# A change to a kernel

A Trainium2 kernel in Tile for eight cores. Each change is traced through the code before it is run; then its result is given, and at the end why.

## The inputs

From the reference program:

~~~python
D_MODEL = 1024
BATCH = 1
SEQ = 512
DEPTH = 1
SSM_HEADS = 16
SSM_HEAD_DIM = 64
SSM_WIDTH = SSM_HEADS * SSM_HEAD_DIM
SSM_GROUPS = 2
SSM_STATE = 128
SSM_CONV = 4
SSM_CHUNK = 256
SSM_CONV_WIDTH = SSM_WIDTH + 2 * SSM_GROUPS * SSM_STATE
MLA_HEADS = 8
MLA_Q_RANK = 384
MLA_KV_RANK = 256
MLA_NOPE_DIM = 128
MLA_ROPE_DIM = 64
MLA_V_DIM = 128
MLA_WIDTH = MLA_HEADS * MLA_V_DIM
MIX_WIDTH = SSM_WIDTH + MLA_WIDTH
ATTN_BLOCK = 128
ROPE_THETA = 10000.0
IN_SPLITS = (SSM_WIDTH, SSM_CONV_WIDTH, SSM_HEADS, MLA_Q_RANK, MLA_KV_RANK, MLA_ROPE_DIM)
IN_WIDTH = sum(IN_SPLITS)
PEER_HEADS = 8
PEER_N_KEYS = 128
PEER_N_EXPERTS = PEER_N_KEYS ** 2
PEER_HALF_DIM = 128
PEER_TOPK = 16
PEER_TOKEN_BLOCK = 128
DEEPNORM_ALPHA = (2.0 * DEPTH) ** 0.25
DEEPNORM_BETA = (8.0 * DEPTH) ** -0.25
NORM_EPS = 1e-5
kernel_name = 'hybrid_ssd_mla_peer_block'
~~~

The reference program's inputs, by name, type and shape, before any split over the cores:

~~~text
x: bfloat16 [1, 512, 1024]
ln_in_g: bfloat16 [1024]
ln_in_b: bfloat16 [1024]
w_in: bfloat16 [1, 1024, 3280]
conv_w: bfloat16 [1, 4, 1536]
conv_b: bfloat16 [1, 1536]
dt_bias: bfloat16 [1, 16]
a_log: bfloat16 [1, 16]
d_skip: bfloat16 [1, 16]
ssm_norm_g: bfloat16 [1, 1024]
q_norm_g: bfloat16 [1, 384]
w_q_b: bfloat16 [1, 384, 1536]
kv_norm_g: bfloat16 [1, 256]
w_kv_b: bfloat16 [1, 256, 2048]
w_out: bfloat16 [1, 2048, 1024]
ln_mix_g: bfloat16 [1, 1024]
ln_mix_b: bfloat16 [1, 1024]
w_query: bfloat16 [1, 1024, 2048]
sub_keys: bfloat16 [1, 8, 2, 128, 128]
u_table: bfloat16 [1, 16384, 1024]
v_table: bfloat16 [1, 16384, 1024]
ln_ffn_g: bfloat16 [1, 1024]
ln_ffn_b: bfloat16 [1, 1024]
~~~

## The kernel

This version passes the check below. Parts that the changes do not touch are left out, as marked.

~~~python
import numpy as np
from concourse import mybir
import concourse.bass as bass
from concourse.libnrt import PhysicalAddress, get_dma_mask_from_physical, logical_to_physical_core_id
AL = mybir.AluOpType
AF = mybir.ActivationFunctionType
F32, F16, BF, I32 = mybir.dt.float32, mybir.dt.float16, mybir.dt.bfloat16, mybir.dt.int32
X = mybir.AxisListType.X
G8 = [list(range(8))]
ALPHA = 2.0 ** 0.25
EPS = 1e-5
def input_shard_spec():
    ax = ("core_a", "core_b", "hbm")
    return {
        "x": (None, ax, None), "u_table": (None, ax, None), "v_table": (None, ax, None),
        "w_q_b": (None, None, ax), "w_kv_b": (None, None, ax),
        "a_log": (None, ax), "d_skip": (None, ax),
        "w_query": (None, None, ax), "sub_keys": (None, ax, None, None, None),
    }
def tables():
    import ml_dtypes
    f16 = np.zeros((128, 520), np.float16)
# ... lines 23 to 32 left out
    f32[:, 128:256] = np.broadcast_to(np.arange(128, dtype=np.int32)[None, :], (128, 128)).view(np.float32)
    half = 32
    inv = (10000.0 ** (-np.arange(half, dtype=np.float64) / half))
    ang = np.arange(512, dtype=np.float64)[None, :] * inv[:, None]
    cs = np.concatenate([np.cos(ang), np.cos(ang), -np.sin(ang), np.sin(ang)], 0).astype(np.float16)
    it = np.repeat(np.arange(128, dtype=np.float16), 16)
    it = np.broadcast_to(it[None, :], (128, 2048)).copy()
    bf = np.zeros((128, 512), np.float32)
    bf[:, 0:128] = p == f
# ... lines 42 to 51 left out
def kernel(tc, ins, outs):
    nc = tc.nc
    V_, S_, T_, P_ = nc.vector, nc.scalar, nc.tensor, nc.gpsimd
# ... lines 55 to 64 left out
    with tc.sbuf_pool(name="big", bufs=1) as pool, tc.sbuf_pool(name="sm", bufs=1) as sm, \
            tc.psum_pool(name="ps", bufs=1) as psp:
        def T(name, shape, dt, off):
            return pool.tile(shape, dt, name=name, offset=off)
        def ps(shape=(128, 512), dt=F32, tag="m"):
            return psp.tile(list(shape), dt, name="ps_" + tag, tag=tag, bufs={"m": 4, "pj": 3, "s": 1}[tag])
        xt = T("xt", [64, 1024], BF, 40960)
        ht = T("ht", [64, 1024], F16, 43008)
        hx = [T(f"hx{h}", [128, 8, 256], F16, 57344 + 4096 * h) for h in range(2)]
        wm = T("wm", [128, 8, 512], BF, 65536)
        wl = T("wl", [128, 8, 720], BF, 73728)
        UT = T("UT", [128, 8, 8, 256], BF, 0)
        Wo = T("Wo", [128, 16, 1024], BF, 86016)
        C0 = 118784
        c16 = sm.tile([128, 520], F16, name="c16t")
        c32 = sm.tile([128, 256], F32, name="c32t")
        rows = sm.tile([13, 128], BF, name="rows")
        rowc = sm.tile([8, 128], BF, name="rowc")
        cbr = sm.tile([128, 256], BF, name="cbr")
        half = sm.tile([128, 512], BF, name="half")
        rowa = sm.tile([16, 128], BF, name="rowa")
        rowb = sm.tile([16, 128], BF, name="rowb")
        hd = sm.tile([80, 4], BF, name="hd")
        selt = sm.tile([128, 66], F16, name="selt")
        skn = sm.tile([128, 2, 128], BF, name="skn")
        subkT = sm.tile([128, 256], BF, name="subkT")
        Wq = T("Wq", [128, 8, 256], BF, 78848)
        cbf = sm.tile([128, 256], BF, name="cbft")
        ones = sm.tile([128, 128], BF, name="ones")
        onek = sm.tile([128, 128], BF, name="onek")
        lnt = [sm.tile([128, 256], BF, name=f"ln{b}") for b in range(2)]
        wqb = T("wqb", [128, 3, 256], BF, 32768)
        wkb = T("wkb", [128, 2, 256], BF, 34304)
        cst = T("cst", [128, 512], F16, 35328)
        cso = sm.tile([128, 64], F16, name="cso")
        idb = sm.tile([128, 128], BF, name="idb")
        S_.dma_start(out=c16[:, 0:128], in_=d16[:, 0:128])
        w_in = i_["w_in"][0].rearrange("(k p) n -> p k n", p=128)
        nc.sync.dma_start(out=xt[:], in_=i_["x"][0])
        S_.dma_start(out=rowa[0:8, :], in_=i_["ln_in_g"].rearrange("(k p) -> k p", p=128))
# ... lines 105 to 115 left out
        aex = sm.tile([2, 1], F32, name="aex")
        P_.dma_start(out=hd[0:2, 1:2], in_=i_["a_log"].rearrange("o h -> h o"))
        P_.dma_start(out=rows[5:13, :], in_=i_["ssm_norm_g"].rearrange("o (k p) -> (o k) p", p=128))
        def load_wm(j, o):
            nc.sync.dma_start(out=wm[:, :, j * 128:(j + 1) * 128], in_=w_in[:, :, bass.ds(o, 128)])
        nc.sync.dma_start(out=cso[:], in_=dcs[:, bass.ds(pid * 64, 64)])
        load_wm(1, obc + 1024)
# ... lines 123 to 126 left out
        def gate(dst, src):
            V_.tensor_copy(dst, src)
# ... lines 129 to 132 left out
        def load_2(src):
            gate(wm[0:1, 0, 0:1], src[:, 0:1])
            load_wm(0, pid * 128 + 1024)
        def load_3(src):
            gate(wqb[0:1, 0, 0:1], src)
            nc.sync.dma_start(out=wqb[:, :, 0:192], in_=wq_)
            nc.sync.dma_start(out=wkb[:], in_=i_["w_kv_b"][0].rearrange("(k p) n -> p k n", p=128))
            nc.sync.dma_start(out=cst[:], in_=dcs[:, :])
            nc.sync.dma_start(out=cbf[:], in_=dbf[:, 256:512])
            nc.sync.dma_start(out=c16[:, 128:520], in_=d16[:, 128:520])
            load_wm(3, pid * 128)
        def load_4(src):
            gate(Wo[0:1, 8, 0:1], src)
            for a, b in ((8, 12), (12, 16), (0, 4), (4, 6)):
                nc.sync.dma_start(out=Wo[:, a:b, :], in_=wo[:, a:b, :])
            for j, n in enumerate(["ln_mix_g", "ln_mix_b"]):
                nc.sync.dma_start(out=rowb[8 * j:8 * j + 8, :], in_=i_[n].rearrange("o (k p) -> (o k) p", p=128))
        def load_5():
            for b, n in enumerate("gb"):
                for q in range(4):
                    nc.sync.dma_start(out=lnt[b][q * 32:(q + 1) * 32, :],
                                      in_=i_[f"ln_ffn_{n}"][0, q * 256:(q + 1) * 256].partition_broadcast(32))
        def load_u(ks):
            for i in ks:
                nc.sync.dma_start_transpose(out=UT[:, i], in_=u[i])
        id16, mask01 = c16[:, 0:128], c16[:, 128:256]
        idbf, onesbf, mnb = idb[:], ones[:], cbf[:, 0:128]
        pav, iot = c32[:, 0:128], c32[:, 128:256].bitcast(I32)
        selB, s4, selh = c16[0:66, 256:512], c16[0:66, 512:516], cbf[0:66, 128:256]
        NOS = mybir.DependencyInfo(mybir.DependencyClass.NoSync, mybir.DependencyReason.DATA)
        def table_after(name, *insts):
            t = S_.preload_act_table_set(name)
            for inst in insts:
                tc.add_manual_dep(t.ins, inst.ins.name, NOS, reason="table set")
        eps = sm.tile([128, 4], F32, name="eps")
# ... lines 168 to 171 left out
        def rsq_pool(dst, var):
            P_.tensor_scalar(out=dst, in0=var, scalar1=EPS, scalar2=None, op0=AL.add)
            P_.tensor_tensor(out=dst, in0=dst, in1=eps[:, 2:3], op=AL.pow)
        def rsq_act(dst, var, scale=1.0):
            S_.activation(dst, var, AF.Ln, bias=eps[:, 0:1], scale=scale)
            S_.activation(dst, dst, AF.Exp, scale=-0.5)
        def exch(pairs, kind):
            with tc.collective(replica_groups=G8, shared_outs=[d[:] for d, _, _ in pairs], sems=1) as cc:
                inc = 0
                for d, s, pat in pairs:
                    inc += cc.remote_dma_broadcast_einops(d[:], s, remote_sem=cc.sems[0], **{kind: pat})
                cc.wait_inc(cc.sems[0], inc, acquire=[d[:] for d, _, _ in pairs])
        def exch2(pairs, kind):
            with tc.collective(replica_groups=G8, shared_outs=[d[:] for d, _, _ in pairs], sems=len(pairs)) as cc:
                incs = [cc.remote_dma_broadcast_einops(d[:], a, remote_sem=cc.sems[n], **{kind: pat})
                        for n, (d, a, pat) in enumerate(pairs)]
                for n, (d, a, pat) in enumerate(pairs):
                    cc.wait_inc(cc.sems[n], incs[n], acquire=[d[:]])
# ... lines 190 to 194 left out
        D0 = L1 + 13312
        ah = T("ah", [66, 512], F16, D0 + 6144)
        st = sm.tile([64, 2, 6], F32, name="st")
        mv = sm.tile([64, 4], F32, name="mv")
        hdf = sm.tile([80, 4], F32, name="hdf")
        aneg = sm.tile([2, 1], F32, name="aneg")
        hTo = sm.tile([128, 8, 64], F16, name="hTo")
# ... lines 202 to 217 left out
        rt = T("rt", [64, 2, 512], F16, L1 + 5120)
        dv, dm = [T(n, [2, 512], F32, D0 + 2048 * i) for i, n in enumerate(["dv", "dm"])]
        acu = T("acu", [2, 512], F32, D0 + 7168)
        dec = T("dec", [128, 2, 1280], F16, A0 + 4096)
        M = T("M", [128, 2, 1280], F16, A0 + 9216)
        cbT = T("cbT", [128, 1280], F16, C0 + 10368)
        xdt = T("xdt", [128, 8, 64], F16, C0 + 12928)
        yS = T("yS", [128, 512], F16, C0 + 13952)
        yf = T("yf", [128, 512], F16, C0 + 14976)
        Pm = T("Pm", [128, 4, 512], F16, D0 + 17408)
        PT = T("PT", [128, 4, 512], F16, A0)
        yM = T("yM", [128, 512], F16, L1 + 9216)
        th = [T(f"th{k}", [128, 512], F32, D0 + 9216 + 2048 * k) for k in range(4)]
        sz = T("sz", [128, 512], F16, C0 + 9344)
        vec = sm.tile([128, 13], F32, name="vec")
        vecc = sm.tile([128, 8], F32, name="vecc")
        veca = sm.tile([128, 16], F32, name="veca")
        vecb = sm.tile([128, 16], F32, name="vecb")
        gbm = sm.tile([128, 2, 8, 64], F16, name="gbm")
        gS = sm.tile([128, 8, 64], F16, name="gS")
        ho = sm.tile([128, 8, 64], F16, name="ho")
        acT = sm.tile([128, 20], F32, name="acT")
        nac = sm.tile([128, 8], F32, name="nac")
        stat = sm.tile([128, 4, 4], F32, name="stat")
        SC = 192.0 ** -0.5
        off = [0, 512, 1024, 896]
        hk = lambda k: hx[k // 4][:, :, (k % 4) * 64:(k % 4 + 1) * 64]
        lk = lambda j: lg[:, :, j * 64:(j + 1) * 64]
        def rope(o, dst, tmp, cs):
            V_.tensor_tensor(out=tmp[:, 0, :], in0=o[0:64, :], in1=cs[0:64, :], op=AL.mult)
            V_.tensor_tensor(out=tmp[:, 1, :], in0=o[64:128, :], in1=cs[64:128, :], op=AL.mult)
            V_.tensor_tensor(out=dst[0:64, :], in0=tmp[:, 0, :], in1=tmp[:, 1, :], op=AL.add)
        ET = mybir.EngineType
        with tc.manual_schedule(engines={ET.PE, ET.DVE, ET.Activation, ET.SP}):
            grp_pe, half_v, half_s = T_.partition_id() // 4, (V_.partition_id() % 2) * 256, (S_.partition_id() % 2) * 256
            wps = ps(tag="s")
            for i in range(8):
                T_.matmul(wps[:], warm[:, 0:128], warm[:], start=True, stop=True)
            V_.bn_stats(st[:, 0, :], xt[:, 0:512])
            V_.tensor_copy(idb[:], id16)
            V_.bn_stats(st[:, 1, :], xt[:, 512:1024])
            V_.bn_aggr(mv[:, 0:2], st[:])
            S_.activation(mv[:, 2:3], mv[:, 1:2], AF.Ln, bias=eps[0:64, 0:1])
            S_.activation(mv[:, 2:3], mv[:, 2:3], AF.Exp, scale=-0.5)
            for b in range(2):
                V_.tensor_scalar(out=ht[:, b * 512:(b + 1) * 512], in0=xt[:, b * 512:(b + 1) * 512], scalar1=mv[:, 0:1],
                                 scalar2=mv[:, 2:3], op0=AL.subtract, op1=AL.mult)
            pt = [ps((128, 256), F16) for h in range(2)]
            for k in range(8):
                T_.transpose(pt[k // 4][:, (k % 4) * 64:(k % 4 + 1) * 64], ht[:, k * 128:(k + 1) * 128], id16[0:64, 0:64])
            rbf = ps((128, 16), BF)
            T_.transpose(rbf[:], rowa[:], idbf[0:16, 0:16])
            V_.tensor_copy(veca[:], rbf[:])
            for i in range(4):
                T_.matmul(wps[:], warm[:, 0:128], warm[:], start=True, stop=True)
            for k in range(8):
                if k < 4:
                    V_.tensor_scalar(out=hTo[:, k, :], in0=pt[0][:, k * 64:(k + 1) * 64], scalar1=veca[:, k:k + 1],
                                     scalar2=veca[:, 8 + k:9 + k], op0=AL.mult, op1=AL.add)
                else:
                    S_.activation(hTo[:, k, :], pt[1][:, (k - 4) * 64:(k - 3) * 64], AF.Identity, bias=veca[:, 8 + k:9 + k],
                                  scale=veca[:, k:k + 1])
            blk = tc.collective(replica_groups=G8, shared_outs=[hx[0][:], hx[1][:], lg[:], bcr[:], rM[:], rS[:]], sems=6)
            cc = blk.__enter__()
            incs = [cc.remote_dma_broadcast_einops(hx[h][:], hTo[:, 4 * h:4 * h + 4].rearrange("p d t -> p (d t)"),
                                                   remote_sem=cc.sems[h], repeat="R p f -> S p R f") for h in range(2)]
            for h in range(2):
                cc.wait_inc(cc.sems[h], incs[h], acquire=[hx[h][:]])
            load_2(hTo[0:1, 7, 0:3])
            V_.memset(lo[64:128, 5, :], 0.0)
            V_.memset(ones[:], 1.0)
            V_.memset(half[:], 0.5)
            V_.memset(onek[:], 1.0 / 1024)
            V_.memset(qp[64:128, :], 0.0)
            V_.memset(dm[:], 1.0)
            V_.memset(ah[:], 0.0)
            pl, pk, pt5 = ps((128, 3, 64)), ps((128, 2, 64)), ps((128, 64), tag="pj")
            for (c, r0, m) in ((656, 0, 64), (0, 64, 16)):
                for k in range(8):
                    T_.matmul(pt5[r0:r0 + m, :], wl[:, k, c:c + m], hTo[:, k, :], start=(k == 0), stop=(k == 7))
            for j in range(5):
                for k in range(8):
                    T_.matmul((pl[:, j, :] if j < 3 else pk[:, j - 3, :]), wl[:, k, 16 + j * 128:144 + j * 128], hTo[:, k, :], start=(k == 0), stop=(k == 7))
            V_.tensor_copy(hdf[64:80, 0:1], hd[64:80, 0:1])
            D_ = slice(64, 80)
            V_.tensor_scalar(out=dq[0][D_], in0=pt5[D_, :], scalar1=hdf[D_, 0:1], scalar2=None, op0=AL.add)
            S_.activation(dq[1][D_], dq[0][D_], AF.Abs)
            V_.tensor_tensor(out=kt[:, 0, :], in0=pt5[0:64, :], in1=cso[0:64, :], op=AL.mult)
            V_.tensor_tensor(out=kt[0:32, 1, :], in0=pt5[32:64, :], in1=cso[96:128, :], op=AL.mult)
            V_.tensor_tensor(out=kt[32:64, 1, :], in0=pt5[0:32, :], in1=cso[64:96, :], op=AL.mult)
            V_.tensor_tensor(out=lo[0:64, 5, :], in0=kt[:, 0, :], in1=kt[:, 1, :], op=AL.subtract)
            rbf = ps((128, 13), BF)
            T_.transpose(rbf[:], rows[:], idbf[0:13, 0:13])
            V_.tensor_copy(vec[:], rbf[:])
            rbf = ps((128, 8), BF)
            T_.transpose(rbf[:], rowc[:], idbf[0:8, 0:8])
            V_.tensor_scalar(out=vecc[:], in0=rbf[:], scalar1=0.5, scalar2=None, op0=AL.mult)
            for j in range(4, 8):
                V_.tensor_scalar(out=diag[:, j, :], in0=id16, scalar1=vecc[:, j:j + 1], scalar2=None, op0=AL.mult)
            S_.activation(dq[1][D_], dq[1][D_], AF.Exp, scale=-1.0)
            S_.activation(sql[:, 0:3], pl[:, 0:3, :], AF.Square, scale=384.0 ** -0.5)
            S_.activation(sql[:, 3:5], pk[:], AF.Square, scale=256.0 ** -0.5)
            V_.tensor_tensor(out=lo[:, 0:3], in0=pl[:], in1=vec[:, 0:3].unsqueeze(2).to_broadcast([128, 3, 64]), op=AL.mult)
            V_.tensor_tensor(out=lo[:, 3:5], in0=pk[:], in1=vec[:, 3:5].unsqueeze(2).to_broadcast([128, 2, 64]), op=AL.mult)
            pss = ps((128, 2, 64))
            for g, (a, b) in enumerate([(0, 3), (3, 5)]):
                for k in range(a, b):
                    T_.matmul(pss[:, g, :], onesbf, sql[:, k, :], start=(k == a), stop=(k == b - 1))
            S_.activation(rl[:], pss[:], AF.Ln, bias=eps[:, 0:1])
            S_.activation(dq[1][D_], dq[1][D_], AF.Ln, bias=eps[D_, 1:2])
            S_.activation(rl[:], rl[:], AF.Exp, scale=-0.5)
            V_.scalar_tensor_tensor(out=dq[2][D_], in0=dq[0][D_], scalar=0.0, in1=dq[1][D_], op0=AL.max, op1=AL.add)
            V_.tensor_copy(lo[D_, 5, :], dq[2][D_])
            V_.tensor_tensor(out=lo[96:112, 5, :], in0=dq[2][D_], in1=lo[D_, 5, :], op=AL.subtract)
            V_.tensor_tensor(out=lo[:, 0:3], in0=lo[:, 0:3], in1=rl[:, 0:1, :].to_broadcast([128, 3, 64]), op=AL.mult)
            V_.tensor_tensor(out=lo[:, 3:5], in0=lo[:, 3:5], in1=rl[:, 1:2, :].to_broadcast([128, 2, 64]), op=AL.mult)
            inc = cc.remote_dma_broadcast_einops(lg[:], lo[:].rearrange("p j t -> p (j t)"), remote_sem=cc.sems[2],
                                                 repeat="R p f -> S p R f")
            load_3(lo[0:1, 4, 0:1])
            S_.activation(aex[:], hd[0:2, 1:2], AF.Exp)
            S_.preload_act_table_set("exp_and_others")
            conv = {}
            def conv_in(j, cp, mid=None):
                o = ps(tag="pj")
                for k in range(8):
                    if k == 6 and mid:
                        mid()
                    T_.matmul(o[:], wm[:, k, j * 128:(j + 1) * 128], hk(k), start=(k == 0), stop=(k == 7))
                uu = T(f"u{j}", [128, 528], F16, C0 + j * 1056)
                V_.memset(uu[:, 0:3], 0.0)
                cp(uu[:, 3:515], o[:])
                conv[j] = uu
            def conv_taps(j, tag):
                o = ps(tag=tag)
                for t in range(4):
                    T_.matmul(o[:], diag[:, j * 4 + t, :], conv[j][:, t:t + 512], start=(t == 0), stop=False)
                T_.matmul(o[:], cbr[:, j * 128:(j + 1) * 128], half[:], start=False, stop=True)
                return o
            conv_in(1, S_.copy)
            obcp = conv_taps(1, "pj")
            S_.activation(th[1][:, 0:256], obcp[:, bass.ds(half_s, 256)], AF.Tanh)
            for j in range(4):
                V_.tensor_scalar(out=diag[:, j, :], in0=id16, scalar1=vecc[:, j:j + 1], scalar2=None, op0=AL.mult)
            V_.scalar_tensor_tensor(out=bco[:], in0=th[1][:, 0:256], scalar=1.0, in1=obcp[:, bass.ds(half_v, 256)], op0=AL.add, op1=AL.mult)
            inc3 = cc.remote_dma_broadcast_einops(bcr[:], bco[:], remote_sem=cc.sems[3], repeat="R p f -> S p R f")
            cc.wait_inc(cc.sems[2], inc, acquire=[lg[:]])
            cc.wait_inc(cc.sems[3], inc3, acquire=[bcr[:]])
            load_4(bco[0:1, 0:1])
            V_.tensor_copy(wqb[:, :, 192:224], wqb[:, :, 160:192])
            V_.tensor_copy(wqb[:, :, 224:256], wqb[:, :, 128:160])
            pd = ps((66, 512))
            conv_in(0, S_.copy, lambda: T_.matmul(pd[:], selt[:], lk(5), start=True, stop=True))
            V_.tensor_tensor_scan(acu[:], dm[:], pd[0:2, :], 0.0, AL.mult, AL.add)
            S_.copy(ah[64:66, :], pd[64:66, :])
            oq = ps()
            for k in range(3):
                T_.matmul(oq[:], wqb[:, k, 128:256], lk(k), start=(k == 0), stop=(k == 2))
            rope(oq, qp, rt, cst)
            okn = ps()
            for k in range(2):
                T_.matmul(okn[:], wkb[:, k, 0:128], lk(3 + k), start=(k == 0), stop=(k == 1))
            S_.copy(kn[:], okn[:])
            oqn = ps()
            for k in range(3):
                T_.matmul(oqn[:], wqb[:, k, 0:128], lk(k), start=(k == 0), stop=(k == 2))
            S_.copy(qn[:], oqn[:])
            ov = ps(tag="m")
            for R in range(8):
                for k in range(2):
                    T_.matmul(ov[(R % 2) * 64:(R % 2 + 1) * 64, (R // 2) * 128:(R // 2 + 1) * 128],
                              lg[:, R, (3 + k) * 64:(4 + k) * 64], wkb[:, k, 128:256], start=(k == 0), stop=(k == 1))
            S_.copy(Vt[:], ov[:].rearrange("p (a b) -> p a b", b=128))
            seg = {}
            def seg_in(e, js, tag):
                o = ps(tag=tag)
                c = 0
                for j in js:
                    w = 512 - 128 * j
                    T_.matmul(o[:, c:c + w], selB[:, e * 128:(e + 1) * 128], ah[:, j * 128:512], start=True, stop=False,
                              skip_group_check=True)
                    T_.matmul(o[:, c:c + 128], mnb, idbf, start=False, stop=True, skip_group_check=True)
                    seg[e, j] = o[:, c:c + w]
                    c += w
            def decay(e, j):
                w = 512 - 128 * j
                S_.activation(dec[:, e, off[j]:off[j] + w], seg[e, j], AF.Exp, bias=nac[:, 2 * j + e:2 * j + e + 1])
            sco = {}
            def scores(i, tag):
                w = 128 * (i + 1)
                o = sco[i] = ps(tag=tag)
                sl = slice(i * 128, (i + 1) * 128)
                T_.matmul(o[:, 0:w], qn[:, sl], kn[:, 0:w], start=True, stop=False)
                T_.matmul(o[:, i * 128:w], idbf, mnb, start=False, stop=True, skip_group_check=True)
                T_.matmul(o[:, 0:w], qp[:, sl], lg[:, 0:2 * i + 2, 320:384], start=False, stop=True)
                V_.tensor_reduce(out=stat[:, i, 0:1], in_=o[:, 0:w], axis=X, op=AL.max)
                V_.tensor_scalar(out=stat[:, i, 1:2], in0=stat[:, i, 0:1], scalar1=-SC, scalar2=None, op0=AL.mult)
            def softmax(i):
                w = 128 * (i + 1)
                S_.activation(Pm[:, i, 0:w], sco[i][:, 0:w], AF.Exp, bias=stat[:, i, 1:2], scale=SC, accum_out=stat[:, i, 2:3])
            def normal(i):
                w = 128 * (i + 1)
                V_.reciprocal(stat[:, i, 3:4], stat[:, i, 2:3])
                V_.tensor_scalar(out=Pm[:, i, 0:w], in0=Pm[:, i, 0:w], scalar1=stat[:, i, 3:4], scalar2=None, op0=AL.mult)
            bcf, g1k = bcr[:].rearrange("p r t -> p (r t)"), grp_pe * 1024
            def cbm(js, tag):
                o = ps(tag=tag)
                c = 0
                for j in js:
                    w = 512 - 128 * j
                    T_.matmul(o[:, c:c + w], bcf[:, bass.ds(g1k + j * 128, 128)], bcf[:, bass.ds(g1k + 512 + j * 128, w)], start=True, stop=True,
                              skip_group_check=True)
                    c += w
                return o[:, 0:c]
            def mul(e, a, src):
                b = a + src.shape[-1]
                V_.tensor_tensor(out=M[:, e, a:b], in0=dec[:, e, a:b], in1=src, op=AL.mult)
            V_.tensor_scalar(out=ah[0:2, :], in0=acu[:], scalar1=aex[:], scalar2=None, op0=AL.mult)
            V_.scalar_tensor_tensor(out=ah[32:34, :], in0=acu[:], scalar=aex[:], in1=ah[0:2, :], op0=AL.mult, op1=AL.subtract)
            scores(3, "pj")
            softmax(3)
# ... lines 438 to 441 left out
            for i in (2, 1, 0):
                softmax(i)
            S_.activation(th[0][:], co[:], AF.Tanh)
            c0 = cbm((0,), "pj")
            S_.copy(cbT[:, 0:512], c0)
            tp = ps((128, 20))
            for j in range(4):
                T_.matmul(tp[:, 4 * j:4 * j + 4], ah[:, j * 128:(j + 1) * 128], s4, start=True, stop=True)
            T_.matmul(tp[:, 16:17], selh, hd[0:66, 2:3], start=True, stop=True)
            V_.tensor_copy(acT[:, 0:17], tp[:, 0:17])
# ... lines 452 to 456 left out
            seg_in(0, (2,), "m")
            zp = ps(tag="pj")
            for k in range(4):
                T_.matmul(zp[:], wm[:, k, 384:512], hk(k), start=(k == 0), stop=False)
            for i in (3, 2, 1, 0):
                normal(i)
            for j in (0, 1, 3, 2):
                decay(0, j)
            seg_in(1, (0,), "m")
            seg_in(1, (1, 3), "m")
            xsT = T("cv0", [128, 512], F16, C0 + 6272)
            V_.scalar_tensor_tensor(out=xsT[:], in0=th[0][:], scalar=1.0, in1=co[:], op0=AL.add, op1=AL.mult)
            mul(0, 0, cbT[:, 0:512])
            o = ps((128, 1024), F16, tag="pj")
            for j, c in ((0, 0), (1, 384), (3, 512)):
                for i in range(j, 4):
                    T_.transpose(o[:, c + i * 128:c + (i + 1) * 128], Pm[:, i, j * 128:(j + 1) * 128], id16)
            for j, c in ((0, 0), (1, 384), (3, 512)):
                V_.tensor_copy(PT[:, j, j * 128:512], o[:, c + j * 128:c + 512])
            c13 = cbm((1, 3), "s")
            decay(1, 0)
            decay(1, 1)
            S_.copy(cbT[:, 512:1024], c13)
            decay(1, 3)
            o = ps((128, 1024), F16, tag="pj")
            for i in range(2, 4):
                T_.transpose(o[:, i * 128:(i + 1) * 128], Pm[:, i, 256:384], id16)
            xp = o[:, 512:1024]
            for j in range(4):
                T_.transpose(xp[:, j * 128:(j + 1) * 128], xsT[:, j * 128:(j + 1) * 128], id16)
            V_.tensor_copy(PT[:, 2, 256:512], o[:, 256:512])
            V_.tensor_tensor(out=xdt[:].rearrange("p (j e) d -> p j e d", j=4), in0=xp.rearrange("p (j e d) -> p j e d", j=4, e=2),
                             in1=a4[:, :, 2:4].unsqueeze(3).to_broadcast([128, 4, 2, 64]), op=AL.mult)
            mul(0, 512, cbT[:, 512:1024])
            mul(1, 0, cbT[:, 0:512])
            mul(1, 512, cbT[:, 512:1024])
            seg_in(1, (2,), "m")
            c2 = cbm((2,), "m")
            decay(1, 2)
            o = ps(tag="s")
            for j in range(4):
                T_.matmul(o[:, j * 128:512], Vt[:, j, :], PT[:, j, j * 128:512], start=(j == 0), stop=True,
                          skip_group_check=(j > 0))
            S_.copy(yM[:], o[:])
            V_.tensor_copy(Wo[0:1, 6, 0:1], M[0:1, 1, 512:513])
            nc.sync.dma_start(out=Wo[:, 6:8, :], in_=wo[:, 6:8, :])
            for k in range(4, 8):
                T_.matmul(zp[:], wm[:, k, 384:512], hk(k), start=False, stop=(k == 7))
            S_.activation(th[3][:], zp[:], AF.Tanh, scale=0.5)
            S_.preload_act_table_set("natural_log_exp_and_others")
            mul(0, 1024, c2)
            mul(1, 1024, c2)
            V_.scalar_tensor_tensor(out=sz[:], in0=th[3][:], scalar=1.0, in1=zp[:], op0=AL.add, op1=AL.mult)
            inc = cc.remote_dma_broadcast_einops(rM[:], yM[:].rearrange("p (s f) -> p s f", s=8), remote_sem=cc.sems[4], rearrange=A2A)
            cc.wait_inc(cc.sems[4], inc, acquire=[rM[:]])
            yp = ps()
            def y_mm(e, j, a, b, first, last):
                a = max(a, j * 128)
                T_.matmul(yp[e * 64:(e + 1) * 64, a:b], xdt[:, 2 * j + e, :], M[:, e, off[j] + a - j * 128:off[j] + b - j * 128],
                          start=first, stop=last, skip_group_check=True)
            for j in (0, 1, 3, 2):
                y_mm(0, j, 0, 512, j == 0, j == 2)
            for h, js in ((0, (0, 1)), (1, (0, 1, 3, 2))):
                for j in js:
                    y_mm(1, j, h * 256, h * 256 + 256, h + j == 0, j == js[-1])
            for h in range(2):
                c = slice(h * 256, (h + 1) * 256)
                V_.scalar_tensor_tensor(out=yf[:, c], in0=xsT[:, c], scalar=dsk, in1=yp[:, c], op0=AL.mult, op1=AL.add)
                V_.tensor_tensor(out=yS[:, c], in0=yf[:, c], in1=sz[:, c], op=AL.mult)
            V_.tensor_copy(Wq[0:1, 0, 0:1], yS[0:1, 0:1])
            nc.sync.dma_start(out=Wq[:], in_=i_["w_query"][0].rearrange("(k p) n -> p k n", p=128))
            V_.tensor_scalar(out=ho[:], in0=hTo[:], scalar1=ALPHA, scalar2=None, op0=AL.mult)
            V_.tensor_scalar(out=gS[:], in0=vec[:, 5:13].unsqueeze(2).to_broadcast([128, 8, 64]), scalar1=0.5, scalar2=None, op0=AL.mult)
            inc = cc.remote_dma_broadcast_einops(rS[:], yS[:].rearrange("p (s f) -> p s f", s=8), remote_sem=cc.sems[5], rearrange=A2A)
            cc.wait_inc(cc.sems[5], inc, acquire=[rS[:]])
            blk.__exit__(None, None, None)
            load_u((0, 1))
            nc.sync.dma_start(out=skn[:], in_=i_["sub_keys"][0, 0].rearrange("h n d -> n h d"))
            nc.sync.dma_start(out=c32[:], in_=d32[:, :])
            sqS = T("sqS", [128, 8, 64], BF, 65536)
            rSg = T("rSg", [128, 8, 64], F16, 66560)
            r16 = T("r16", [128, 8, 64], F16, 67584)
            sqr = T("sqr", [128, 8, 64], BF, 68608)
            x2T = T("x2T", [128, 8, 64], F16, 69632)
            rsb = sm.tile([128, 64], F32, name="rsb")
            st2 = sm.tile([128, 3, 64], F32, name="st2")
            mr = sm.tile([128, 2, 64], F16, name="mr")
# ... lines 544 to 557 left out
            V_.tensor_copy(gbm[:], vecb[:].rearrange("p (a b) -> p a b", a=2).unsqueeze(3).to_broadcast([128, 2, 8, 64]))
            V_.tensor_tensor(out=rm[:], in0=ho[:], in1=p3(pM[:]), op=AL.add)
            S_.activation(sqS[:], rS[:], AF.Square)
            for d in range(8):
# ... lines 562 to 569 left out
            for n, h in enumerate(ha):
                w = h.stop - h.start
                V_.tensor_tensor(out=r16[:, h], in0=p3(pS[n][:, 0:w * 64]), in1=bc(rsb[:], w), op=AL.mult)
                V_.tensor_tensor(out=r16[:, h], in0=r16[:, h], in1=rm[:, h], op=AL.add)
                if n == 0:
                    S_.activation(sqr[:, h], r16[:, h], AF.Square)
                else:
                    V_.tensor_tensor(out=sqr[:, h], in0=r16[:, h], in1=r16[:, h], op=AL.mult)
            for h in ha:
                for c, z in ((0, r16), (64, sqr)):
                    for d in range(h.start, h.stop):
                        T_.matmul(pm[:, c:c + 64], onek[:], z[:, d, :], start=(c + d == 0), stop=(d == 7), skip_group_check=True)
            V_.tensor_copy(mr[:, 0, :], pm[:, 0:64])
            V_.tensor_tensor(out=st2[:, 0, :], in0=mr[:, 0, :], in1=mr[:, 0, :], op=AL.mult)
            V_.tensor_tensor(out=st2[:, 1, :], in0=pm[:, 64:128], in1=st2[:, 0, :], op=AL.subtract)
            S_.activation(st2[:, 2, :], st2[:, 1, :], AF.Ln, bias=eps[:, 0:1])
            S_.activation(mr[:, 1, :], st2[:, 2, :], AF.Exp, scale=-0.5)
            for h in hs:
                V_.tensor_tensor(out=r16[:, h], in0=r16[:, h], in1=bc(mr[:, 0, :], 4), op=AL.subtract)
# ... lines 589 to 591 left out
            def keep_up(n):
                for i in range(n):
                    T_.matmul(wps[:], onesbf, Wo[:, 0, 0:512], start=True, stop=True)
            keep_up(7)
            xa = [T(f"xa{h}", [128, 8, 256], F16, 32768 + 4096 * h) for h in range(2)]
            for h in hs:
                V_.tensor_tensor(out=x2T[:, h], in0=r16[:, h], in1=bc(mr[:, 1, :], 4), op=AL.mult)
                V_.tensor_tensor(out=x2T[:, h], in0=x2T[:, h], in1=gbm[:, 1, h], op=AL.add)
            exch2([(xa[h], x2T[:, 4 * h:4 * h + 4].rearrange("p d t -> p (d t)"), "R p f -> S p R f") for h in range(2)], "repeat")
            Vx = T("Vx", [128, 16, 1024], BF, C0)
            V_.tensor_copy(Vx[0:1, 0:1, 0:1], x2T[0:1, 4, 0:1].unsqueeze(2))
            x2 = sm.tile([128, 256], F16, name="x2")
            x2a = sm.tile([128, 8, 32], F16, name="x2a")
            V_.tensor_scalar(out=x2a[:], in0=x2T[:, :, 32:64], scalar1=ALPHA, scalar2=None, op0=AL.mult)
            o = ps((128, 256), F16)
            for d in range(8):
                T_.transpose(o[(d // 2) * 32:(d // 2 + 1) * 32, (d % 2) * 128:(d % 2 + 1) * 128], x2T[:, d, 0:32], id16)
            V_.tensor_copy(x2[:], o[:])
            o = ps((128, 256), BF)
            for h in range(2):
                T_.transpose(o[:, h * 128:(h + 1) * 128], skn[:, h, :], idbf)
            V_.tensor_copy(subkT[:], o[:])
            S_.preload_act_table_set("gelu_and_others")
            keep_up(4)
        with tc.manual_schedule(engines={ET.PE, ET.SP}):
            xk = lambda k: xa[k // 4][:, :, (k % 4) * 64:(k % 4 + 1) * 64]
            v = i_["v_table"][0].rearrange("(n p) d -> p n d", p=128)
            E0 = C0 + 49152
            iot16 = T("iot16", [128, 128, 16], F16, E0)
            load_u(range(2, 8))
            nc.sync.dma_start(out=iot16[:], in_=dit[:, :].rearrange("p (n t) -> p n t", t=16))
            def load_v(h):
                nc.sync.dma_start(out=Vx[:, h * 4:(h + 1) * 4, :], in_=v[:, h * 4:(h + 1) * 4, :])
            load_v(0)
            hg = T("hg", [128, 16, 512], F16, C0 + 32768)
            xc = lambda k: xa[k // 4][:, :, (k % 4) * 64:(k % 4 + 1) * 64].rearrange("p r (c t) -> p c r t", c=4)
            gelu = []
            def u_mm(i):
                o = ps(tag="pj")
                for k in range(8):
                    T_.matmul(o[:], UT[:, i // 2, k, (i % 2) * 128:(i % 2 + 1) * 128], xc(k), start=(k == 0), stop=(k == 7))
                gelu.append(S_.activation(hg[:, i, :], o[:], AF.Gelu))
            qT = T("qT", [128, 2, 512], F16, E0 + 4096)
            for h in range(2):
                o = ps()
                for k in range(8):
                    T_.matmul(o[:], Wq[:, k, h * 128:(h + 1) * 128], xk(k), start=(k == 0), stop=(k == 7))
                S_.copy(qT[:, h, :], o[:])
            u_mm(0)
            pk0 = T("pk0", [128, 8, 128], F32, 40960)
            pk1 = T("pk1", [128, 8, 128], F32, 45056)
            t16_ = T("t16_", [128, 4, 2, 16], F32, 49152)
            for a in range(2):
                o = ps()
                for ii in range(2):
                    i = 2 * a + ii
                    for h in range(2):
                        T_.matmul(o[:, (2 * ii + h) * 128:(2 * ii + h + 1) * 128], qT[:, h, i * 128:(i + 1) * 128],
                                  subkT[:, h * 128:(h + 1) * 128], start=True, stop=True)
                V_.scalar_tensor_tensor(out=pk0[:, a * 4:(a + 1) * 4, :].bitcast(I32),
                                        in0=o[:].bitcast(I32).rearrange("p (a b) -> p a b", b=128), scalar=~0x7F,
                                        in1=iot.unsqueeze(1).to_broadcast([128, 4, 128]),
                                        op0=AL.bitwise_and, op1=AL.bitwise_or)
            for i in range(1, 6):
                u_mm(i)
            for g in range(8):
                d = t16_[:, g // 2, g % 2, :]
                V_.max(d[:, 0:8], pk0[:, g, :])
                V_.match_replace(out=pk1[:, g, :], in_to_replace=d[:, 0:8], in_values=pk0[:, g, :], imm_value=-3.0e38)
                V_.max(d[:, 8:16], pk1[:, g, :])
            tv = T("tv", [128, 4, 2, 16], F32, 49664)
            ti = T("ti", [128, 4, 2, 16], I32, 50176)
            nm = sm.tile([128, 4, 2, 1], F32, name="nm")
            V_.tensor_scalar(out=tv[:].bitcast(I32), in0=t16_[:].bitcast(I32), scalar1=~0x7F, scalar2=None, op0=AL.bitwise_and)
            V_.tensor_scalar(out=ti[:, :, 0, :], in0=t16_[:, :, 0, :].bitcast(I32), scalar1=0x7F, scalar2=7,
                             op0=AL.bitwise_and, op1=AL.logical_shift_left)
            V_.tensor_scalar(out=ti[:, :, 1, :], in0=t16_[:, :, 1, :].bitcast(I32), scalar1=0x7F, scalar2=None, op0=AL.bitwise_and)
            V_.tensor_copy(nm[:, :, 0, :], tv[:, :, 0, 0:1])
            V_.tensor_scalar(out=nm[:, :, 1, :], in0=tv[:, :, 1, 0:1], scalar1=1.0, scalar2=None, op0=AL.add)
            V_.tensor_tensor(out=tv[:], in0=tv[:], in1=nm[:].to_broadcast([128, 4, 2, 16]), op=AL.subtract)
            NCD = 54
# ... lines 673 to 676 left out
            for (a, na, nb) in [(0, 1, 16), (1, 1, 8), (2, 2, 5), (4, 4, 3), (8, 8, 1)]:
                n = na * nb
                for (dst, src, op) in ((cv, tv, AL.add), (ci, ti, AL.bitwise_or)):
                    if nb == 1:
                        V_.tensor_tensor(out=dst[:, :, o0:o0 + n], in0=src[:, :, 0, a:a + na],
# ... lines 682 to 699 left out
            sme = sm.tile([128, 4, 2], F32, name="sme")
            V_.tensor_scalar(out=tw[:].bitcast(I32), in0=tt[:].bitcast(I32), scalar1=~0x3FFF, scalar2=None, op0=AL.bitwise_and)
            S_.activation(tw[:], tw[:], AF.Tanh, bias=eps[:, 3:4], scale=0.5)
            V_.tensor_scalar(out=ij[:, 0], in0=tt[:].bitcast(I32), scalar1=0x780, scalar2=7,
                             op0=AL.bitwise_and, op1=AL.logical_shift_right)
# ... lines 705 to 710 left out
            td = T("td", [128, 4, 16], F32, 56320)
            V_.tensor_scalar(out=td[:], in0=tw[:], scalar1=-1.0, scalar2=1.0, op0=AL.mult, op1=AL.add)
            V_.reciprocal(td[:], td[:])
            V_.scalar_tensor_tensor(out=tw[:], in0=tw[:], scalar=1.0, in1=td[:], op0=AL.add, op1=AL.mult)
            V_.tensor_reduce(out=sme[:, :, 0], in_=tw[:], axis=X, op=AL.add)
            V_.reciprocal(sme[:, :, 1], sme[:, :, 0])
            V_.tensor_tensor(out=pkk[:, :, 2, 0:16], in0=tw[:], in1=sme[:, :, 1:2].to_broadcast([128, 4, 16]), op=AL.mult)
# ... lines 718 to 722 left out
            pg = [sm.tile([128, 64], F16, name=f"pg{c}") for c in range(4)]
            exch([(pg[c], pks[c * 32:c * 32 + 16, :, :], "R k S f -> S (R k) f") for c in range(4)], "rearrange")
        with tc.manual_schedule(engines={ET.PE, ET.SP, ET.DVE}):
            AI = T("AI", [128, 4, 128, 16], F16, 86016)
            BJ = T("BJ", [128, 4, 128, 16], F16, 102400)
# ... lines 728 to 730 left out
            AS = T("AS", [128, 8, 16], F16, 73728)
            AR = T("AR", [128, 16, 16], F16, 73984)
            U_AT = [(6, 7, 8, 9), (10,), (11,), (12,)]
# ... lines 734 to 745 left out
            for c in range(4):
                for i in U_AT[c]:
                    u_mm(i)
                for b in range(4):
# ... lines 750 to 755 left out
                    else:
                        S_.copy(dst, src)
                with tc.collective(replica_groups=G8, shared_outs=[Gr[c]], sems=1) as cc:
                    inc = cc.remote_dma_broadcast_einops(Gr[c].rearrange("p s i t -> p s (i t)"),
# ... lines 760 to 781 left out
            def vmm(h, ds, tag, dst):
                o = ps((128, 256 * len(ds)), tag=tag)
                for e, d in enumerate(ds):
                    for i in range(16):
                        T_.matmul(o[:, e * 256:(e + 1) * 256], Vx[:, i, d * 128:(d + 1) * 128], hg[:, i, h * 256:(h + 1) * 256],
                                  start=(i == 0), stop=(i == 15), skip_group_check=True)
                for e in range(len(ds)):
                    S_.copy(dst(e).rearrange("p r (c t) -> p c r t", c=2),
                            o[:, e * 256:(e + 1) * 256].rearrange("p (c r t) -> p c r t", c=2, r=8))
            def vpart(h, q):
                vmm(h, (2 * q, 2 * q + 1), "m" if (h, q) in ((0, 3), (1, 0)) else "pj", lambda e: vs[:, h, q, :, e, :])
                exch([(vr[h][q], vs[:, h, q], "R p S e f -> S p R e f")], "rearrange")
            def vlast():
                for e in range(2):
                    vmm(1, (6 + e,), "pj", lambda _: ws[:, e])
                exch2([(vl[e], ws[:, e], A2A) for e in range(2)], "rearrange")
            def fin(h, d):
                return fins[h][(d // 2) * 32:(d // 2 + 1) * 32, (d % 2) * 128:(d % 2 + 1) * 128]
            def vsum(h, q):
                a = vr[h][q]
                for w in (4, 2, 1):
                    V_.tensor_tensor(out=a[:, 0:w], in0=a[:, 0:w], in1=a[:, w:2 * w], op=AL.add)
            def turn(h):
                fins.append(ps((128, 256), F32, tag="m"))
                for q, a in enumerate(vr[h]):
                    for e in range(2):
                        T_.matmul(fin(h, 2 * q + e), a[:, 0, e, :], id16, start=(e == 0), stop=(h == 0), skip_group_check=True)
            out = outs[0][0].rearrange("(r t) d -> t r d", r=8)
            def final(h):
                m2 = sm.tile([128, 2], F32, name=f"m2{h}")
                q2 = sm.tile([128, 4], F32, name=f"q2{h}")
                st3 = sm.tile([128, 6], F32, name=f"st3{h}")
                if h == 0:
                    V_.scalar_tensor_tensor(out=r3[h][:], in0=x2[:], scalar=ALPHA, in1=fins[h][:], op0=AL.mult, op1=AL.add)
                    r = r3[h]
                else:
                    r = fins[h]
                V_.bn_stats(st3[:], r[:])
                V_.bn_aggr(m2[:], st3[:])
                V_.scalar_tensor_tensor(out=m2[:, 1:2], in0=m2[:, 0:1], scalar=m2[:, 0:1], in1=m2[:, 1:2], op0=AL.mult, op1=AL.add)
                o = ps((128, 2), tag="s")
                T_.matmul(o[:], pav, m2[:], start=True, stop=True)
                V_.tensor_scalar(out=q2[:, 2:3], in0=o[:, 0:1], scalar1=o[:, 0:1], scalar2=o[:, 1:2], op0=AL.mult, op1=AL.subtract)
                rsq_act(q2[:, 3:4], q2[:, 2:3], -1.0)
                V_.scalar_tensor_tensor(out=r3[h][:], in0=r[:], scalar=o[:, 0:1], in1=lnt[0][:], op0=AL.subtract, op1=AL.mult)
                V_.scalar_tensor_tensor(out=ob[h][:], in0=r3[h][:], scalar=q2[:, 3:4], in1=lnt[1][:], op0=AL.mult, op1=AL.add)
                if h == 0:
                    exch([(oa[h], ob[h][:], "R p f -> S p R f")], "repeat")
# ... lines 830 to 843 left out
            def store(h, eng, r0, r1, src):
                for q in range(4):
                    eng[q % len(eng)].dma_start(out=out[h * 32:(h + 1) * 32, r0:r1, q * 256:(q + 1) * 256],
                                                in_=src[q * 32:(q + 1) * 32])
        with tc.manual_schedule(engines={ET.PE, ET.DVE, ET.Activation, ET.SP}):
# ... lines 849 to 866 left out
            for e in range(2):
                a = vl[e]
                for w in (4, 2):
                    V_.tensor_tensor(out=a[:, 0:w], in0=a[:, 0:w], in1=a[:, w:2 * w], op=AL.add)
                for w in range(2):
                    T_.matmul(fin(1, 6 + e), a[:, w, :], id16, start=False, stop=(w == 1), skip_group_check=True)
            final(1)
            store(1, (S_,), 0, 1, ob[1][:].unsqueeze(1))
# ... lines 875 to 877 left out
~~~

## The check

Each version is built for the chip and then run in the instruction-level simulator with its race detector on. The run must end, and the outputs must be finite and agree with the reference within bounds. A version can fail by a data race, a semaphore race, a deadlock, NaN or inf, wrong values, a read of memory that it has not written, or a refusal by the build. The simulator fills memory that was never written with NaN and refuses most reads of bytes that still belong to an earlier tile. Tile gives a tile its slot at its first write; tiles of one tag take their slots in the order in which the code first writes them, while other ready work may be reordered; a deadlock over slots is found when the kernel is built. The race detector takes semaphore waits and drains, with what follows from them, as order. Queue order serves between TensorE's matmuls and transposes, except in the row-tile case below; on another engine it does not order a compute instruction's write after an earlier compute instruction's read, whatever the distance. It also counts as data races, when nothing orders them, two engines on one PSUM bank and 32-partition quadrant, reads included; two matmuls from different row tiles of one tiling mode into one bank and quadrant; and two Pool instructions in which different Q7 cores both read or both write the same 16 partitions, the cores being counted from each operand's start partition. A wait on an engine's compute instruction covers its earlier compute instructions. Most reads of SBUF or PSUM bytes last written under another tensor's name are refused, padding included.

## Change 1, to the kernel above

~~~diff
--- before.py
+++ after.py
@@ -250,8 +250,11 @@
         ET = mybir.EngineType
         with tc.manual_schedule(engines={ET.PE, ET.DVE, ET.Activation, ET.SP}):
             grp_pe, half_v, half_s = T_.partition_id() // 4, (V_.partition_id() % 2) * 256, (S_.partition_id() % 2) * 256
+            V_.memset(ones[:], 1.0)
+            V_.memset(half[:], 0.5)
+            V_.memset(onek[:], 1.0 / 1024)
             wps = ps(tag="s")
-            for i in range(8):
+            for i in range(6):
                 T_.matmul(wps[:], warm[:, 0:128], warm[:], start=True, stop=True)
             V_.bn_stats(st[:, 0, :], xt[:, 0:512])
             V_.tensor_copy(idb[:], id16)
@@ -285,12 +288,7 @@
                 cc.wait_inc(cc.sems[h], incs[h], acquire=[hx[h][:]])
             load_2(hTo[0:1, 7, 0:3])
             V_.memset(lo[64:128, 5, :], 0.0)
-            V_.memset(ones[:], 1.0)
-            V_.memset(half[:], 0.5)
-            V_.memset(onek[:], 1.0 / 1024)
             V_.memset(qp[64:128, :], 0.0)
-            V_.memset(dm[:], 1.0)
-            V_.memset(ah[:], 0.0)
             pl, pk, pt5 = ps((128, 3, 64)), ps((128, 2, 64)), ps((128, 64), tag="pj")
             for (c, r0, m) in ((656, 0, 64), (0, 64, 16)):
                 for k in range(8):
@@ -340,7 +338,7 @@
             def conv_in(j, cp, mid=None):
                 o = ps(tag="pj")
                 for k in range(8):
-                    if k == 6 and mid:
+                    if k == 2 and mid:
                         mid()
                     T_.matmul(o[:], wm[:, k, j * 128:(j + 1) * 128], hk(k), start=(k == 0), stop=(k == 7))
                 uu = T(f"u{j}", [128, 528], F16, C0 + j * 1056)
@@ -358,13 +356,13 @@
             S_.activation(th[1][:, 0:256], obcp[:, bass.ds(half_s, 256)], AF.Tanh)
             for j in range(4):
                 V_.tensor_scalar(out=diag[:, j, :], in0=id16, scalar1=vecc[:, j:j + 1], scalar2=None, op0=AL.mult)
+            V_.memset(dm[:], 1.0)
+            V_.memset(ah[:], 0.0)
             V_.scalar_tensor_tensor(out=bco[:], in0=th[1][:, 0:256], scalar=1.0, in1=obcp[:, bass.ds(half_v, 256)], op0=AL.add, op1=AL.mult)
             inc3 = cc.remote_dma_broadcast_einops(bcr[:], bco[:], remote_sem=cc.sems[3], repeat="R p f -> S p R f")
             cc.wait_inc(cc.sems[2], inc, acquire=[lg[:]])
             cc.wait_inc(cc.sems[3], inc3, acquire=[bcr[:]])
             load_4(bco[0:1, 0:1])
-            V_.tensor_copy(wqb[:, :, 192:224], wqb[:, :, 160:192])
-            V_.tensor_copy(wqb[:, :, 224:256], wqb[:, :, 128:160])
             pd = ps((66, 512))
             conv_in(0, S_.copy, lambda: T_.matmul(pd[:], selt[:], lk(5), start=True, stop=True))
             V_.tensor_tensor_scan(acu[:], dm[:], pd[0:2, :], 0.0, AL.mult, AL.add)
@@ -493,6 +491,9 @@
             seg_in(1, (2,), "m")
             c2 = cbm((2,), "m")
             decay(1, 2)
+            for k in range(4, 8):
+                T_.matmul(zp[:], wm[:, k, 384:512], hk(k), start=False, stop=(k == 7))
+            S_.activation(th[3][:], zp[:], AF.Tanh, scale=0.5)
             o = ps(tag="s")
             for j in range(4):
                 T_.matmul(o[:, j * 128:512], Vt[:, j, :], PT[:, j, j * 128:512], start=(j == 0), stop=True,
@@ -500,13 +501,10 @@
             S_.copy(yM[:], o[:])
             V_.tensor_copy(Wo[0:1, 6, 0:1], M[0:1, 1, 512:513])
             nc.sync.dma_start(out=Wo[:, 6:8, :], in_=wo[:, 6:8, :])
-            for k in range(4, 8):
-                T_.matmul(zp[:], wm[:, k, 384:512], hk(k), start=False, stop=(k == 7))
-            S_.activation(th[3][:], zp[:], AF.Tanh, scale=0.5)
             S_.preload_act_table_set("natural_log_exp_and_others")
+            V_.scalar_tensor_tensor(out=sz[:], in0=th[3][:], scalar=1.0, in1=zp[:], op0=AL.add, op1=AL.mult)
             mul(0, 1024, c2)
             mul(1, 1024, c2)
-            V_.scalar_tensor_tensor(out=sz[:], in0=th[3][:], scalar=1.0, in1=zp[:], op0=AL.add, op1=AL.mult)
             inc = cc.remote_dma_broadcast_einops(rM[:], yM[:].rearrange("p (s f) -> p s f", s=8), remote_sem=cc.sems[4], rearrange=A2A)
             cc.wait_inc(cc.sems[4], inc, acquire=[rM[:]])
             yp = ps()
@@ -632,11 +630,13 @@
                     T_.matmul(o[:], UT[:, i // 2, k, (i % 2) * 128:(i % 2 + 1) * 128], xc(k), start=(k == 0), stop=(k == 7))
                 gelu.append(S_.activation(hg[:, i, :], o[:], AF.Gelu))
             qT = T("qT", [128, 2, 512], F16, E0 + 4096)
+            qo = [ps(), ps()]
+            for a in range(2):
+                for h in range(2):
+                    for k in range(4 * a, 4 * a + 4):
+                        T_.matmul(qo[h][:], Wq[:, k, h * 128:(h + 1) * 128], xk(k), start=(k == 0), stop=(k == 7))
             for h in range(2):
-                o = ps()
-                for k in range(8):
-                    T_.matmul(o[:], Wq[:, k, h * 128:(h + 1) * 128], xk(k), start=(k == 0), stop=(k == 7))
-                S_.copy(qT[:, h, :], o[:])
+                S_.copy(qT[:, h, :], qo[h][:])
             u_mm(0)
             pk0 = T("pk0", [128, 8, 128], F32, 40960)
             pk1 = T("pk1", [128, 8, 128], F32, 45056)
~~~

### Trace

1. The hunks, in order.
   - H1: the memsets of `ones`, `half` and `onek` move to the top of the manual schedule, and the warm loop goes from 8 to 6 matmuls into `wps` (tag `s`).
   - H2: those three memsets leave their old place; those of `dm` and `ah` leave it too.
   - H3: `mid` in `conv_in` fires at k == 2 instead of k == 6 (PSUM tile `pd`, tag `m`, beside `o`, tag `pj`).
   - H4: `dm` and `ah` are now set after the `diag` loop; the two `tensor_copy` lines that write `wqb[:, :, 192:224]` and `wqb[:, :, 224:256]` are removed.
   - H5: `zp` matmuls k = 4..7 and the Tanh into `th[3]` move before the `yM` product.
   - H6: the old lines go, and `sz` moves before `mul(0, 1024, c2)`.
   - H7: the `qT` matmuls use two `m` tiles, `qo[0]` and `qo[1]`, with k split 0..3 and 4..7.

2. H1. `ones`, `half` and `onek` are SBUF tiles of the `sm` pool with their own space, and VectorE memsets are legal there. First readers are `onesbf` in the `pss` matmul, `half` in `conv_taps`, and `onek` much later. All follow the new writes in program order, across engines, where Tile adds the wait. The warm matmuls write only `wps`, whose values nothing printed uses. Two fewer cost nothing in value. Closed by the order of writers and readers.

3. H2 and the first part of H4. Does anyone read `dm` or `ah` before the new memsets? `dm` is first read by `V_.tensor_tensor_scan(acu[:], dm[:], pd[0:2, :], ...)`, after them. `ah` is first written in part by `S_.copy(ah[64:66, :], pd[64:66, :])`, also later, so the memset does not wipe a result. That copy is on ScalarE and the memset on VectorE over the same rows: a write after a write that Tile tracks. `ah` spans D0+6144 to D0+7168, `acu` starts at D0+7168, `dm` spans D0+2048 to D0+4096, and `th[0]` starts at D0+9216, so the earlier Tanh into `th[1]` at D0+11264 touches neither. Tiles declared in the left-out lines 202 to 217 cannot be placed here. On the printed lines this closes.

4. H3. `conv_in(0, ...)` runs k = 0, 1, then `pd` from `selt` and `lk(5)`, then k = 2..7. Does the inserted group clear bits of the open one? `o` has tag `pj` and `pd` tag `m`, and PSUM tiles are padded to a bank, so the zero regions differ; the Trainium skill's PSUM page limits a `first_mm` clear to the output's own bank and quadrants. `lk(5)` reads `lg`, acquired by `cc.wait_inc(cc.sems[2], inc, acquire=[lg[:]])` before. `conv_in(1, S_.copy)` passes no `mid`. Closed.

5. H4, the removed copies. Who writes columns 192 to 255 of `wqb`? The tile is `T("wqb", [128, 3, 256], BF, 32768)`, 512 bytes per k slice. The printed writers under that name are:
   - the gate `gate(wqb[0:1, 0, 0:1], src)`, one element;
   - `nc.sync.dma_start(out=wqb[:, :, 0:192], in_=wq_)`, columns 0 to 191 of each slice.

   The two removed lines filled 192 to 223 from 160 to 191, and 224 to 255 from 128 to 159: the swapped rope halves. No added line in the diff writes these columns, and `load_3` still stops at 192.

6. Are those columns still read? The query rope product is `T_.matmul(oq[:], wqb[:, k, 128:256], lk(k), start=(k == 0), stop=(k == 2))`, unchanged. At k = 0 the stationary operand is columns 128 to 255; 128 to 191 come from the DMA, 192 to 255 from nobody. k = 1 and k = 2 are the same in their slices. That is 64 columns, 128 bytes, in each of three slices on 128 partitions.

7. Could the contents be harmless? Output partitions 64 to 127 of `oq` come from these columns. `rope(oq, qp, rt, cst)` multiplies `o[64:128, :]` by `cs[64:128, :]` into `tmp[:, 1, :]` and adds it to `dst[0:64, :]`, so `qp[0:64]` takes them directly and every `scores(i, tag)` uses `qp`. The columns are needed. `UT` ends at byte 32768 (8 × 8 × 256 × 2), so it does not overlap `wqb`. `xa0` does, at 32768, but is written only later. The bytes are thus either never written, or hold some tile from a left-out line under another name. Either way the read at the first `oq` matmul is illegitimate. The finding holds on every schedule, because a missing writer does not depend on order.

8. H5 and H6. `zp` is one `pj` tile, started by k = 0..3, and k = 4..7 still follow with `start=False`. Between them other groups use other live tiles, so no other clear reaches its bank. The moved matmuls need only `wm` columns 384 to 511 and `hk(k)`, both already read by k = 0..3. The Tanh precedes the preload of `natural_log_exp_and_others`, as before. `sz` reads `th[3]` and `zp` (one PSUM tensor input) after both are complete. `mul` reads `c2` in PSUM with `dec` in SBUF, also one PSUM input. Closed.

9. H7. `qo` holds two of four `m` slots. For a = 0, h = 0 does k = 0..3 with start at k = 0; h = 1 the same in another bank; a = 1 finishes both, with stop at k = 7. Each bank sees one start, and the interleaving is across banks. `S_.copy` follows both. The next `m` tiles, in the `a` loop, have further slots and wait only on those copies. Closed.

10. Weighing. Every other move keeps its writers before its readers. The removal in H4 leaves `wqb[:, k, 192:256]` without a writer while `oq` still reads them. That read is met early in the run, before any score, and is certain. NaN downstream would be its consequence, as unwritten memory is filled with NaN, but the read comes first. The forecast is a failure by reading memory that was never written, or that another tile wrote.

Verdict before the run: it reads memory that it has not written, or goes out of bounds (chance of passing: 3 in 100).

### Result

The version read memory that it had not written, or went out of bounds.

~~~text
concourse.bass_interp.WorkerFailure: Worker process crashed during simulation: 1 (exit code 1), 2 (exit code 1), 4 (exit code 1)
Worker 1 raised RuntimeError: Attempt to read data for sbuf tensor wqb_131 (id: 32) accessed memory that's partially uninitialized
(The other workers' errors are in this exception's `raised`, and on stderr.)
~~~

## Trying a fix

Steps 5 to 7 already found this fault: sbuf tensor `wqb_131` is `wqb`, and its columns 192 to 255 lost their only printed writers. "Partially uninitialized" fits `oq` reading 128 to 255. Both removed copies must return, after `load_3` and before `oq`.

~~~diff
--- before.py
+++ after.py
@@ -364,4 +364,6 @@
             cc.wait_inc(cc.sems[3], inc3, acquire=[bcr[:]])
             load_4(bco[0:1, 0:1])
+            V_.tensor_copy(wqb[:, :, 192:224], wqb[:, :, 160:192])
+            V_.tensor_copy(wqb[:, :, 224:256], wqb[:, :, 128:160])
             pd = ps((66, 512))
             conv_in(0, S_.copy, lambda: T_.matmul(pd[:], selt[:], lk(5), start=True, stop=True))
~~~

The two copies fill all 64 missing columns from columns that the DMA wrote, and Tile makes `oq` wait for them. They need no new space, slot or semaphore count. The remaining risk is a fault hidden by the early stop: the later memset of `dm` and `ah` beside left-out tiles, the earlier `zp` group, or the interleaved `qo` groups. On the printed lines each keeps writers before readers, so a pass is likely. Chance of passing: 91 in 100.

The patched version passed the check.

The patched version passed, though it was not run on a chip. The patch cures the fault and gives up one part of the change, the removal of the two copies. The run does not prove any other hunk alone. "Both removed copies must return" is too strong: loads of the same columns into 192 to 255 would serve too. The copies could also stand after the scan, before the `oq` loop.

## Why change 1 failed

What decides the case is the rule that a version can fail by a read of memory that it has not written, stated in the check's text; here the `oq` matmul makes that read. Before the change the two copies, placed ahead of the `oq` loop, protected these lines.

A chip would be harmed as well, by the code: `rope` adds what comes from those columns into `qp`, which every `scores` call uses. Any bytes there other than the two swapped halves would give wrong query values and so wrong attention scores (not run).

The trace in hindsight. The forecast was right and by the true cause: steps 5, 6 and 7 hold. One detail of step 8 is false: the moved `zp` matmuls, k = 4..7, read `hx[1]` and the k = 4..7 slices of `wm`, which k = 0..3 do not read. Its closing holds all the same, because `conv_in` had already read `hx[1]` and the single load `load_wm(3, pid * 128)` fills all eight slices of those `wm` columns. Step 9 is too strong in saying that the `m` tiles of the `a` loop "wait only on those copies": their matmuls also read `subkT`, which an earlier VectorE copy writes. Its closing holds. Steps 3 and 7 left lines 202 to 217 and other unprinted tiles open; the message's wording points to unwritten bytes rather than another tile's. The patched version keeps the other moves of the change and passed, so the closings of steps 2, 3, 4, 8 and 9 stand under the check for these moves together; that settles nothing about a chip.

To carry over. When a change deletes a write that fills all or part of a tile, list every remaining writer by column range and compare it with the slices still read, here `wqb[:, k, 128:256]` against a load that stops at 192.
